# A change to a kernel

A Trainium2 kernel in raw Bass. Each change is traced through the code before it is run; then its result is given, and at the end why.

## The inputs

From the reference program:

~~~python
D_MODEL = 1024
BATCH = 1
SEQ = 512
DEPTH = 1
CHUNK = 64
N_MEM = 256
EPS = 1e-6
NEG_INF = -1e30
N_NORMS = 6
BRANCH_DIM = D_MODEL // 2
N_BRANCH = 3
HEAD_DIM = 64
A_Q_HEADS = BRANCH_DIM // HEAD_DIM
A_KV_HEADS = 2
A_GROUP = A_Q_HEADS // A_KV_HEADS
A_Q_DIM = A_Q_HEADS * HEAD_DIM
A_KV_DIM = A_KV_HEADS * HEAD_DIM
WINDOW = 128
WINDOW_CHUNKS = WINDOW // CHUNK
ATT_BLOCK = 128
SGU_CHUNK = 128
SGU_GROUPS = 4
SGU_DIM = BRANCH_DIM
SGU_GROUP_DIM = SGU_DIM // SGU_GROUPS
POOL_WINDOWS = (2, 4, 8, 16)
POOL_GROUPS = 4
POOL_DIM = BRANCH_DIM
POOL_GROUP_DIM = POOL_DIM // POOL_GROUPS
IN_SIZES = (A_Q_DIM, A_KV_DIM, A_KV_DIM, SGU_DIM, SGU_DIM, POOL_DIM, N_BRANCH * D_MODEL)
IN_DIM = A_Q_DIM + 2 * A_KV_DIM + 2 * SGU_DIM + POOL_DIM + N_BRANCH * D_MODEL
MEM_HEADS = 4
MEM_HEAD_DIM = 128
MEM_DIM = MEM_HEADS * MEM_HEAD_DIM
D_FF = 4 * D_MODEL
MLA_HEADS = 8
MLA_Q_RANK = 384
MLA_KV_RANK = 256
MLA_NOPE_DIM = 64
MLA_ROPE_DIM = 32
MLA_V_DIM = 64
FOX_HEADS = 8
def setup_inputs(seed=0):
    out = dict(first_inputs(seed))
    for name, value in second_inputs(seed + 1).items():
        if name != "x":
            out[name + "_2"] = value
    return out
def setup_inputs(seed=0):
    import zlib
    import numpy as np
    out = dict(_drawn_inputs(seed))
    spreads = {}
    factors = {'attn_sinks': 8.0,
     'b_ada_2': 8.0,
     'norm1_g_2': 8.0,
     'mla_qa_g_2': 8.0,
     'mla_kva_g_2': 8.0,
     'w_uq_2': 4.902,
     'mla_q_g_2': 8.0,
     'mla_k_g_2': 8.0,
     'fox_q_g_2': 8.0,
     'fox_k_g_2': 8.0,
     'b_f_2': 4.184,
     'norm2_g_2': 8.0}
    for name, (base, spread) in spreads.items():
        noise = np.random.default_rng([zlib.crc32(name.encode()), seed]).standard_normal(out[name].shape)
        drawn = base * np.exp(spread * noise) if base else spread * noise
        out[name] = __import__('jax').numpy.asarray(drawn.astype(out[name].dtype))
    for name, factor in factors.items():
        out[name] = (out[name] * factor).astype(out[name].dtype)
    return out
~~~

## The kernel

This version passes the check below. Parts that the changes do not touch are left out, as marked.

~~~python
import math
from contextlib import ExitStack
import numpy as np
import concourse.bass as bass
from concourse import mybir
F32 = mybir.dt.float32
U32 = mybir.dt.uint32
I32 = mybir.dt.int32
ALU = mybir.AluOpType
ACT = mybir.ActivationFunctionType
AX_X = mybir.AxisListType.X
P = 128
SEQ = 512
NT = SEQ // P
HALVES = 2
TH = NT // HALVES
W = TH * P
D = 1024
KB = D // P
N_MEM = 256
EPS = 1e-6
FAR = 1e30
FF_BLOCKS = 32
CH = 1024
RING = 5
ADA_RING = 8
TOPK = 16
HEADS = 8
N_KEYS = 128
QK = 96
FQK = 66
ROPE_HALF = 16
POOL_PAD = 16
CW = W + POOL_PAD
ROWS_PER_TILE = HEADS * TOPK
HALF_ROWS = TH * ROWS_PER_TILE
N_ROWS_ALL = NT * ROWS_PER_TILE
U_BUFS = 8
V_BUFS = 8
PH = 2
PAIR = PH * TOPK
PAIRS = HEADS // PH
GT = P // TOPK
V_LAG = PAIR + 8
V_HELD = 24
HELD_FROM = 8
CG = 32
N_CG = P // CG
PER_HEAD = TOPK // N_CG
PER_PAIR = PH * PER_HEAD
WIDE = N_CG * P
V_ALONE = N_ROWS_ALL - V_LAG
def v_place(n):
    m = n - V_ALONE
    if m < 0:
        return 0, n % V_BUFS, n // V_BUFS
    k = m % (U_BUFS + V_BUFS)
    if k < U_BUFS:
        return 1, k, N_ROWS_ALL // U_BUFS + m // (U_BUFS + V_BUFS)
    return 0, k - U_BUFS, V_ALONE // V_BUFS + m // (U_BUFS + V_BUFS)
def group_of(n):
    return PER_HEAD * (n % N_CG) + n % TOPK // N_CG
COLS = {}
# ... lines 64 to 68 left out
N_COLS = _at
ROWS = {}
# ... lines 71 to 74 left out
N_ROWS = _at
CST = {"ident": slice(0, 128), "mask_band": slice(128, 384), "mask_causal": slice(384, 896),
       "inv_freq": slice(896, 912), "iota": slice(912, 944), "tri": slice(944, 1072), "nibble": slice(1072, 1104),
       "place": slice(1104, 1112), "group": slice(1112, 1128)}
N_CST = 1128
STREAM = (("sgu_v", 4), ("pool_c", 4), ("sgu_u", 4), ("v_attn", 1), ("q_attn", 4), ("k_attn", 1),
          ("gate0", 8), ("branch0", 4), ("gate1", 8), ("branch1", 4), ("gate2", 8), ("branch2", 4),
          ("out", 8), ("kv_mem_k", 4), ("kv_mem_v", 4), ("q_mem", 4), ("o_mem", 4), ("up", 32), ("down", 32),
          ("cq_ckv", 5), ("misc", 1), ("fox_v", 4), ("uq", 3), ("ukv", 2), ("fox_q", 4), ("fox_k", 4), ("o2", 8), ("pq", 16))
N_CHUNKS = sum(n for _, n in STREAM)
FIRST_CHUNK = {}
# ... lines 86 to 89 left out
ORDER = [list(range(N_CHUNKS)),
         [c for c in range(N_CHUNKS) if not FIRST_CHUNK["kv_mem_k"] <= c < FIRST_CHUNK["q_mem"]]]
OUTS = (("ss0", 1), ("sgu_v", 2), ("ss_mem", 1), ("pool_c", 4), ("sgu_u", 4), ("v_attn", 2), ("q_attn", 4), ("k_attn", 1), ("sp", 4), ("pooled", 4),
        ("gate0", 8), ("branch0", 8), ("gate1", 8), ("branch1", 8), ("gate2", 8), ("branch2", 8), ("out", 8), ("ss1", 1),
        ("kv_mem_k", 4), ("ss2", 1), ("kv_mem_v", 2), ("q_mem", 4), ("o_mem", 8), ("ss3", 2), ("up", 32), ("down", 8), ("ss5", 1), ("mod_cols", 1), ("ss6", 1), ("mod_rows", 8),
        ("cq", 5), ("misc", 2), ("ss_latent", 2), ("fox_v", 2), ("uq", 4), ("ukv", 4), ("fox_q", 2), ("fox_k", 2), ("fcum", 1),
        ("kT", 4), ("qT", 4), ("fkT", 4), ("fqT", 4), ("x_tok", 4), ("o2", 4), ("ss_next", 1), ("h2T", 4), ("pq", 32))
ONCE = ("ss0", "ss_mem", "kv_mem_k", "kv_mem_v", "mod_cols", "mod_rows", "ss_next")
LIN = [{}, {}]
_at = 0
for _h in range(HALVES):
    for _name, _n in OUTS:
        if _h and _name in ONCE:
            continue
        LIN[_h][_name] = _at
        _at += _n
    LIN[_h]["end"] = _at
def ks_out(h, t):
    return (2 if h == 0 else 4 * h + 4 if h < HEADS - 1 else 4 * h + 2) + t
STAGES = ("norm0", "sgu", "qkv", "band", "sp", "branch0", "branch1", "branch2", "out", "norm1", "q_mem", "mem", "o_mem",
          "norm2", "up", "down", "norm3", "cq", "lat", "fox_qk", "turn", "mla", "fturn", "fox", "o2", "h2", "pq", "end")
MAGIC = 12582912.0
TWO_PI_A = 6.28125
TWO_PI_B = 0.0019350051879882812
TWO_PI_C = 2 * math.pi - TWO_PI_A - TWO_PI_B
class Steps:
    def __init__(self, eng, own):
        self.eng, self.own, self.count = eng, own, {}
    def __call__(self, ins, sem=None):
        sem = self.own if sem is None else sem
        n = self.count.get(sem.name, 0) + 1
        self.count[sem.name] = n
        ins.then_inc(sem, 1)
        self.eng.wait_ge(sem, n)
class Pace:
    HEAD, BOTH, TAIL, BEHIND = 2.6, 3.6, 1.9, 6.0
    def __init__(self):
        self.mark, self.lin = {}, []
    def at(self, hf, stage, part=0.0):
        a = self.mark[hf, stage]
        b = self.mark[hf, STAGES[STAGES.index(stage) + 1]] if stage != "end" else a
        return a + part * (b - a)
    def dot(self, n):
        if n >= HALF_ROWS:
            return math.inf
        first = self.mark[0, "pq"] + 12.0
        return first + self.HEAD * min(n, V_LAG) + self.BOTH * max(n - V_LAG, 0)
    def batch(self, b):
        i = N_CG * b + N_CG - 1
        if i >= HALF_ROWS - V_HELD:
            return math.inf
        last = HALF_ROWS - 1 - V_LAG
        return self.dot(V_LAG + min(i, last)) + max(i - last, 0) * self.TAIL + self.BEHIND
class Between:
    def __init__(self, work):
        self.work, self.next = work, next(work)
    def until(self, now):
        while self.next is not None and self.next <= now:
            self.next = next(self.work, None)
    def rest(self):
        while self.next is not None:
            self.next = next(self.work, None)
def attention_plan():
    plan = {}
    u = g = r = 0
    ro_prev = None
    for hf in range(HALVES):
        for kind, heads in (("band", 8), ("mem", 4), ("mla", 8), ("fox", 8)):
            units = []
            for tl in range(TH):
                t = TH * hf + tl
                for h in range(heads):
                    if kind == "band":
                        blocks = [tl, tl + 1] if t else [1]
                    elif kind == "mem":
                        blocks = [0, 1]
                    else:
                        blocks = list(range(t + 1))
                    units.append(dict(u=u, g=g, t=t, tl=tl, hf=hf, h=h, blocks=blocks, last=h == heads - 1))
                    u += 1
                g += 1
            n = len(units)
            ends = {}
            for i in range(n + 6):
                if 2 <= i <= n + 1:
                    units[i - 2]["r"] = r
                    r += 1
                if 3 <= i <= n + 2 and units[i - 3]["last"]:
                    ends[i + 2] = units[i - 3]
                if i in ends:
                    ends[i]["ro"], ends[i]["ro_prev"] = r, ro_prev
                    ro_prev = r
                    r += 1
            plan[hf, kind] = dict(units=units, heads=heads, dv=512 // heads, end=u, ends=ends)
    return plan
def build(nc, T, out):
    plan = attention_plan()
    pace = Pace()
    with ExitStack() as ctx:
        def sb(name, shape, dt=F32):
            return ctx.enter_context(nc.sbuf_tensor(name, shape, dt))
        def sem(name):
            return ctx.enter_context(nc.semaphore(name))
# ... lines 193 to 195 left out
        main = sb("main", [P, V0 + V_BUFS * D])
        def region(lo, *shape):
            n = int(np.prod(shape))
            v = main[:, lo:lo + n]
            if len(shape) == 2:
                return v.rearrange("p (a b) -> p a b", a=shape[0])
            if len(shape) == 3:
                return v.rearrange("p (a b c) -> p a b c", a=shape[0], b=shape[1])
            return v
# ... lines 205 to 281 left out
        def sm(n):
            at[0] += n
            return small[:, at[0] - n:at[0]]
# ... lines 285 to 303 left out
        dots = sb("dots", [P, 2, PAIR])
# ... lines 305 to 309 left out
        def h2_of(t):
            return h2_a[:, t, :] if t < TH else h2_b[:, t - TH, :]
        def row_of(hf, s):
            return mod[:, 2 + s, :] if hf == 0 else rows_b[:, s, :]
        kT_d = nc.dram_tensor("kT_d", (QK, HEADS, W), F32).ap()
        fkT_d = nc.dram_tensor("fkT_d", (FQK, HEADS, W), F32).ap()
        v_mla_d = nc.dram_tensor("v_mla_d", (P, TH, 512), F32).ap()
        v_fox_d = nc.dram_tensor("v_fox_d", (P, TH, 512), F32).ap()
        kmT_d = nc.dram_tensor("kmT_d", (P, 4, N_MEM), F32).ap()
        vm_d = nc.dram_tensor("vm_d", (P, 2, 512), F32).ap()
        rows_d = nc.dram_tensor("rows_d", (1, 3 * D), F32).ap()
        x2_d = nc.dram_tensor("x2_d", (P, TH, D), F32).ap()
        psum = [ctx.enter_context(nc.psum_tensor(f"bank{i}", [P, 512], F32)) for i in range(8)]
# ... lines 323 to 335 left out
        S = {n: sem(n) for n in names}
# ... lines 337 to 342 left out
        def _(sp):
            w = T["w_stream"]
            done = [0]
            def weights(hf, first, last):
                for c in ORDER[hf]:
                    if first <= c < last:
                        n = done[0]
                        if n >= RING:
                            sp.wait_ge(S["w_used"], n - RING + 1)
                        sp.dma_start(ring[:, n % RING, :], w[c]).then_inc(w_landed[n % RING], 16)
                        done[0] += 1
            sp.dma_start(cols[:, :], T["cols"]).then_inc(S["cols_in"], 16)
            o2, pq = FIRST_CHUNK["o2"], FIRST_CHUNK["pq"]
            for hf in range(HALVES):
                if hf == 0:
                    weights(0, 0, o2 + RING - 1)
                else:
# ... lines 360 to 377 left out
                    for h in range(HEADS):
                        sp.wait_ge(S["s_ready"], mla[HEADS + h]["u"] + 1)
                        sp.dma_start(kT[0:FQK, h, 0:W], fkT_d[:, h, :]).then_inc(S["fox_back"], 16)
                    sp.wait_ge(S["av_done"], plan[1, "mla"]["end"])
                    sp.dma_start(v_mla[:, 0:TH, :], v_fox_d).then_inc(S["vfox_back"], 16)
                sp.wait_ge(S["av_done"], plan[hf, "fox"]["end"])
                if hf == 0:
                    sp.wait_ge(S["mla_saved"], 32)
# ... lines 386 to 402 left out
            for t in range(NT):
                sp.wait_ge(S["y_ready"], t + 1)
                sp.dma_start(out[t * P:(t + 1) * P, :], x_back[:, t, :] if t < TH else x_tok[:, t - TH, :]).then_inc(S["stored"], 16)
            sp.wait_ge(S["stored"], 16 * NT)
        @block.gpsimd
        def _(gp):
# ... lines 409 to 430 left out
            def gather(rows_buf, table, slot, where, landed):
                gp.indirect_dma_start(rows_buf[:, slot, :], None, table,
                                      bass.IndirectOffsetOnAxis(ap=where, axis=0)).then_inc(landed[slot], 16)
            def gather_u(n):
                t, j = n // ROWS_PER_TILE, n % ROWS_PER_TILE
                if j % TOPK == 0:
                    gp.wait_ge(S["routed"], n // TOPK + 1)
                if n == 0:
                    gp.wait_ge(S["h2_ready"], TH)
                    gp.wait_ge(S["rows_saved"], 16)
                if n >= U_BUFS:
                    gp.wait_ge(S["u_used"], n - U_BUFS + 1)
                gather(u_rows, T["peer_u"], n % U_BUFS, idx[:, t % 2, j:j + 1], u_landed)
# ... lines 444 to 467 left out
        def _(pe):
# ... lines 469 to 474 left out
            EARLY, LATE, FIRST = 4.0, 5.0, 4.0
            def tick(us):
                clock[0] += us
                if experts_now[0] is not None:
                    experts_now[0].until(clock[0] - LATE)
            def fill():
                if experts_now[0] is not None:
                    experts_now[0].until(clock[0] + EARLY)
            def mmw(o, lhsT, rhs, **kw):
                ins = pe.matmul(o, lhsT, rhs, **kw)
                if release[0]:
                    ins.then_inc(S["w_used"], release[0])
                    release[0] = 0
                return ins
            def take():
                c = chunk[0]
                chunk[0] += 1
                pe.wait_ge(w_landed[c % RING], 16 * (c // RING + 1))
                return ring[:, c % RING, :]
            def bank():
                n = lin[0] - 3
                if n > 0:
                    pe.wait_ge(S["lin_evacuated"], n)
                lin[0] += 1
                return psum[(lin[0] - 1) % 4]
            def results(ins, n=1):
                ins.then_inc(S["lin_ready"], n)
                pace.lin += [clock[0]] * n
            def linear_fm(src, n_chunks, kb=KB, first_wait=None):
                for c in range(n_chunks):
                    w = take()
                    for m in range(KB // kb):
                        b = bank()
                        for k in range(kb):
                            if first_wait is not None and c == 0 and m == 0:
                                first_wait(k)
                            last = mmw(b[:, 0:W], w[:, (m * kb + k) * P:(m * kb + k + 1) * P], src[:, k, :],
# ... lines 512 to 515 left out
            def tok_chunks(banks, src, c0, c1, n_chunks, width, kb=KB, first_wait=None):
                for c in range(c0, c1):
                    w = take()
                    for kk in range(kb // n_chunks):
                        k = c * (kb // n_chunks) + kk
                        if first_wait is not None:
                            first_wait(k)
                        for t in range(TH):
# ... lines 524 to 528 left out
            def linear_tok(src, n_chunks, width, kb=KB, first_wait=None):
                banks = [bank() for _ in range(TH)]
                results(tok_chunks(banks, src, 0, n_chunks, n_chunks, width, kb, first_wait), TH)
            norms = [0]
            sq_seen = [0]
            def sums(nb, first=0, sq=sqT):
                b = bank()
                for k in range(nb):
                    sq_seen[0] += 1
                    pe.wait_ge(S["sq_ready"], sq_seen[0])
                    for t in range(TH):
                        last = mm(b[:, t:t + 1], sq[:, first + k, t * P:(t + 1) * P], ones[:, 0:1],
                                  start=k == 0 and t == 0, stop=k == nb - 1, skip_group_check=True)
                results(last)
            def spread():
                norms[0] += 1
                fill()
                pe.wait_ge(S["diag_ready"], norms[0])
                mm(rbc, ones[:, :], diag[:, :, :], start=True, stop=True).then_inc(S["rbc_ready"], 1)
            def norm():
                sums(KB)
                spread()
                clock[0] += 8.0
                fill()
            h_seen = [0]
            def h_block(k):
                pe.wait_ge(S["h_ready"], h_seen[0] + k + 1)
            def attend(hf, kind, each, q_of, k_of, v_of):
# ... lines 557 to 559 left out
                def turned_room(r):
                    if r >= 2:
                        pe.wait_ge(S["pt_copied"], r - 1)
                for i in range(n + 6):
# ... lines 564 to 580 left out
                    if 3 <= i <= n + 2:
# ... lines 582 to 586 left out
                        for j, kb_ in enumerate(x["blocks"]):
                            last = mm(o_bank[:, x["h"] * dv:(x["h"] + 1) * dv], probsT[:, u % 2, j * P:(j + 1) * P],
                                      v_of(x, kb_), start=j == 0, stop=j == len(x["blocks"]) - 1)
                        last.then_inc(S["av_done"], 1)
                    if i in ends:
# ... lines 592 to 597 left out
                    tick(each)
                pe.wait_ge(S["pt_copied"], ends[max(ends)]["ro"] + 1)
            def turn_idx(k):
                pe.wait_ge(S["e_ready"], k + 1)
                if k >= 1:
                    pe.wait_ge(S["wide_ready"], PH * k)
                for h in range(PH):
                    last = mm(turn_bank[:, h * TOPK:(h + 1) * TOPK], placed_e[:, h * P:(h + 1) * P], cst[:, CST["group"]],
                              start=True, stop=True)
                last.then_inc(S["idx_turned"], 1)
            def turn_w(k):
                pe.wait_ge(S["w_ready"], k + 1)
                pe.wait_ge(S["idxT_ready"], k + 1)
                for h in range(PH):
                    last = pe.transpose(turn_bank[:, (h + 1) * P:(h + 2) * P], placed_w[:, h * P:(h + 1) * P], ident)
                last.then_inc(S["w_turned"], 1)
            def combine(b):
                for s in range(N_CG):
                    second, slot, before = v_place(N_CG * b + s)
                    pe.wait_ge((v_landed, u_landed)[second][slot], 16 * (before + 1))
                h, i = divmod(b, PER_HEAD)
                t, q = divmod(b, CG)
                if i == 0:
                    pe.wait_ge(S["wide_ready"], h + 1)
                if q == 0 and t >= 1:
                    pe.wait_ge(S["y_freed"], t)
                for half in range(2):
                    for s in range(N_CG):
                        lo = h % PH * WIDE + i * P + s * CG
                        second, slot, _ = v_place(N_CG * b + s)
                        last = mm(y_bank[half][s * CG:(s + 1) * CG, :], w_wide[:, lo:lo + CG],
                                  (v_rows, u_rows)[second][:, slot, half * 512:(half + 1) * 512],
                                  start=q == 0, stop=q == CG - 1, skip_group_check=True)
                last.then_inc(S["v_used"], 1)
            def experts():
                for k in range(NT * PAIRS):
                    b = PER_PAIR * k
                    if k == 0:
                        yield pace.dot(8)
                        turn_idx(0)
                        yield pace.batch(0) - 8.0
                        turn_w(0)
                    for q in range(PER_PAIR):
                        ends_half = (k + 1) % (TH * PAIRS) == 0
                        if q == (4 if ends_half else 1) and k + 1 < NT * PAIRS:
                            yield math.inf if ends_half else pace.batch(b + q) - 1.0
                            turn_idx(k + 1)
                        if q == PER_PAIR - 1 and k + 1 < NT * PAIRS:
                            yield pace.batch(b + q) - 1.0
                            turn_w(k + 1)
                        yield pace.batch(b + q) + (FIRST if (b + q) % CG == 0 else 0.0)
                        combine(b + q)
            def dense(hf):
                def mark(stage):
                    pace.mark[hf, stage] = clock[0]
                mark("norm0")
                if hf == 0:
                    pe.wait_ge(S["consts_in"], 16)
                    pe.wait_ge(S["ones_ready"], 2)
                    norm()
                mark("sgu")
                linear_tok(hT, 4, 512, first_wait=h_block)
                if hf == 0:
                    sums(KB)
                linear_fm(hT, 4)
                if hf == 0:
                    spread()
                linear_fm(hT, 4)
                mark("qkv")
                linear_tok(hT, 1, P)
                linear_fm(hT, 5)
                h_seen[0] += KB
                mark("band")
                pe.wait_ge(S["q_zero"], hf + 1)
                if hf:
                    pe.wait_ge(S["prev_ready"], 1)
                attend(hf, "band", 2.0,
                       lambda x: q1T[:, x["h"], x["tl"] * P:(x["tl"] + 1) * P],
                       lambda x, k0, nk: k1T[:, k0:k0 + nk],
                       lambda x, b: v1[:, b, x["h"] // 4 * 64:x["h"] // 4 * 64 + 64])
                mark("sp")
# ... lines 679 to 700 left out
                linear_fm(merged, 8)
                mark("norm1")
                norm()
                if hf == 0:
                    pe.wait_ge(S["mem_ready"], KB)
# ... lines 706 to 769 left out
                mark("lat")
                def linear_latent(first, nb, width):
                    ws = []
                    for half in range(2):
# ... lines 774 to 798 left out
                def heads_fm(src, width):
                    for j in range(HEADS // 2):
                        b = bank()
                        for q in range(2):
                            for t in range(TH):
                                last = pe.transpose(b[0:width, (q * TH + t) * P:(q * TH + t + 1) * P], src[:, t, 2 * j + q, :], ident)
                        results(last)
                    tick(6.0)
# ... lines 807 to 856 left out
                if hf == 0:
                    experts_now[0] = Between(experts())
                pe.wait_ge(S["lin_evacuated"], LIN[hf]["pq"])
                pe.wait_ge(S["sub_in"], 16 * (hf + 1))
                def key_scores(h):
                    pe.wait_ge(S["lin_evacuated"], LIN[hf]["pq"] + ((2, 6)[h] if h < 2 else 4 * h))
                    for t in range(TH):
                        b = bank()
                        for p in range(2):
                            last = mm(b[:, p * P:(p + 1) * P], qpT[:, (2 * h + p) % KB, t * P:(t + 1) * P],
                                      sub_keys[:, 2 * h + p, :], start=True, stop=True)
                        results(last)
                    tick(1.0)
# ... lines 870 to 882 left out
        def _(ac):
            lin = [0]
            def ready(n=1, between=True):
                lin[0] += n
                if between:
                    experts_now.until(pace.lin[lin[0] - 1])
                ac.wait_ge(S["lin_ready"], lin[0])
                return psum[(lin[0] - 1) % 4]
            def evac(dst, func=ACT.Copy, width=512, rows_=P, src=None, **kw):
                b = ready()
                s = b[0:rows_, 0:width] if src is None else src(b)
                ac.activation(dst, s, func, **kw).then_inc(S["lin_evacuated"], 1)
            def squares(src_of, nb, wait=None, sq=sqT):
                for k in range(nb):
                    if wait is not None:
                        wait(k)
                    ac.activation(sq[:, k, :], src_of(k), ACT.Square).then_inc(S["sq_ready"], 1)
            norms = [0]
            def norm_std(width, std=std):
                norms[0] += 1
                b = ready(between=False)
                if norms[0] > 1:
                    ac.wait_ge(S["diag_ready"], norms[0] - 1)
                ac.activation(std, b[:, 0:TH], ACT.Sqrt, scale=1.0 / width, bias=eps[:, 0:1]).then_inc(S["lin_evacuated"], 1)
# ... lines 907 to 937 left out
            def gate_exp(k):
                ac.wait_ge(S["gate_arg"], k + 1)
                g = gate_w[:, k % 2, :]
                ac.activation(g, g, ACT.Exp).then_inc(S["gate_exp"], 1)
            def gelu(k):
                ac.wait_ge(S["u_used"], PAIR * (k + 1))
                ac.activation(dots[:, k % 2, :], dots[:, k % 2, :], ACT.Gelu_apprx_tanh).then_inc(S["gl_ready"], 1)
            def widen(h):
                k = h // PH
# ... lines 947 to 957 left out
            def experts():
                for k in range(NT * PAIRS):
                    b = PER_PAIR * k
                    yield pace.dot(PAIR * k + 20)
                    gate_exp(k)
                    yield pace.dot(PAIR * k + PAIR - 1) + 3.0
                    gelu(k)
                    yield pace.batch(b - 1) if b % (TH * CG) else pace.batch(b) - 6.0
                    widen(PH * k)
                    yield pace.batch(b) - 2.0
                    widen(PH * k + 1)
            experts_now = Between(experts())
            def until(hf, stage, part=0.0):
                if hf:
                    experts_now.until(pace.at(hf, stage, part))
# ... lines 973 to 1024 left out
                def z_evac(k):
                    b = ready()
                    ac.activation(sqT[:, k, :], b[:, 0:W], ACT.Square).then_inc(S["sq_ready"], 1)
                    ac.activation(zT[:, k, :], b[:, 0:W], ACT.Copy).then_inc(S["lin_evacuated"], 1)
                def residual_squares(k):
                    squares(lambda b: xT[:, b, :], KB, wait=lambda b: ac.wait_ge(S["x_ready"], KB * (3 * hf + k) + b + 1))
# ... lines 1031 to 1095 left out
                def tok_squares(n, src, width):
                    if n >= 1:
                        ac.wait_ge(S["tok_ss"], 4 * hf + n)
                    ac.wait_ge(S["lin_evacuated"], lin[0])
                    ac.activation(sq_tok[:, 0:TH * HEADS * width].rearrange("p (a d) -> p a d", d=width), src, ACT.Square)\
                      .then_inc(S["tok_std"], 1)
                def tok_std(n, width):
                    ac.wait_ge(S["tok_ss"], 4 * hf + n + 1)
                    ac.activation(r_tok, ss_tok, ACT.Sqrt, scale=1.0 / width, bias=eps[:, 0:1]).then_inc(S["tok_std"], 1)
# ... lines 1105 to 1130 left out
                def heads_fm(dst, width, cut):
                    for j in range(HEADS // 2):
                        evac(dst[0:width, 2 * j:2 * j + 2, cut], src=lambda b: b[0:width, :].rearrange("p (a b) -> p a b", a=2))
# ... lines 1134 to 1177 left out
                def key_scores(h):
                    for t in range(TH):
                        evac(score_of[TH * hf + t][:, 2 * h * P:2 * (h + 1) * P], width=2 * P)
# ... lines 1181 to 1194 left out
        def _(ve):
            st = Steps(ve, S["dve_own"])
            norms = [0]
            def evacuated(n):
                experts_now.until(pace.lin[n - 1])
                ve.wait_ge(S["lin_evacuated"], n)
            def spread(sums_out, std=std, rstd=rstd):
                norms[0] += 1
                ve.wait_ge(S["lin_evacuated"], sums_out + 1)
                st(ve.reciprocal(rstd, std))
                st(ve.tensor_tensor(diag[:, :, :], ident.unsqueeze(1).to_broadcast([P, TH, P]),
                                    rstd.unsqueeze(2).to_broadcast([P, TH, P]), ALU.mult), S["diag_ready"])
                ve.wait_ge(S["rbc_ready"], norms[0])
            def scale_blocks(dst, src, gain, nb, sem_):
                for k in range(nb):
                    st(ve.scalar_tensor_tensor(dst[:, k, :], src[:, k, :], gain[:, k:k + 1], rbc, ALU.mult, ALU.mult), sem_)
            def residual(gain, sums_out):
                spread(sums_out)
                for k in range(KB):
                    st(ve.scalar_tensor_tensor(zT[:, k, :], zT[:, k, :], gain[:, k:k + 1], rbc, ALU.mult, ALU.mult))
                    st(ve.tensor_tensor(xT[:, k, :], xT[:, k, :], zT[:, k, :], ALU.add), S["x_ready"])
            def attend(hf, kind):
# ... lines 1217 to 1220 left out
                for i in range(n + 5):
                    until(hf, kind, i / (n + 6))
                    if i < n:
# ... lines 1224 to 1230 left out
                        if kind == "band":
                            st(ve.tensor_tensor_reduce(out=s[:, 0:nk], in0=s[:, 0:nk], in1=cst[:, CST["mask_band"]][:, 256 - nk:256],
                                                       scale=1.0, scalar=3.0e38, op0=ALU.add, op1=ALU.min, accum_out=mx[:, pr, h:h + 1]))
                            st(ve.tensor_tensor(low, mx[:, pr, h:h + 1], rows[:, ROWS["sinks"]][:, h:h + 1], ALU.min), S["neg_ready"])
                        elif kind == "mem":
                            st(ve.tensor_reduce(low, s[:, 0:nk], axis=AX_X, op=ALU.min), S["neg_ready"])
                        else:
                            st(ve.tensor_tensor_reduce(out=s[:, 0:nk], in0=s[:, 0:nk], in1=causal, scale=1.0, scalar=3.0e38,
                                                       op0=ALU.add, op1=ALU.min, accum_out=low), S["neg_ready"])
                        if x["last"] and kind == "band":
                            st(ve.tensor_tensor(sink_e[:, pr, :], neg_m[:, pr, :], rows[:, ROWS["sinks"]], ALU.subtract), S["sink_arg"])
                    if i in ends:
                        x = ends[i]
                        g, pr = x["g"], x["g"] % 2
                        ve.wait_ge(S["av_done"], x["u"] + 1)
                        if kind == "band":
                            ve.wait_ge(S["sink_exp"], x["t"] + 1)
                            st(ve.tensor_tensor(row_sum[:, pr, :], row_sum[:, pr, :], sink_e[:, pr, :], ALU.add))
                        st(ve.reciprocal(row_sum[:, pr, 0:heads], row_sum[:, pr, 0:heads]))
                        if x["ro_prev"] is not None:
                            ve.wait_ge(S["pt_ready"], x["ro_prev"] + 1)
                        st(ve.tensor_tensor(o_tok.rearrange("p (h d) -> p h d", h=heads),
                                            o_bank[:, :].rearrange("p (h d) -> p h d", h=heads),
                                            row_sum[:, pr, 0:heads].unsqueeze(2).to_broadcast([P, heads, dv]), ALU.mult), S["o_normed"])
            def top16(vals, v_out, i_out):
                st(ve.max(v_out[:, 0:8], vals))
                st(ve.max_index(i_out[:, 0:8], v_out[:, 0:8], vals))
                st(ve.match_replace(vals, v_out[:, 0:8], vals, -3.0e38))
                st(ve.max(v_out[:, 8:16], vals))
                st(ve.max_index(i_out[:, 8:16], v_out[:, 8:16], vals))
            def route(n):
                t, h = n // HEADS, n % HEADS
                hf = t // TH
                hs = slice(h * TOPK, (h + 1) * TOPK)
                best = best_v[:, h % PH * TOPK:(h % PH + 1) * TOPK]
                ve.wait_ge(S["lin_evacuated"], LIN[hf]["pq"] + ks_out(h, t % TH) + 1)
                for p in range(2):
                    if p:
                        yield
                    k = 2 * h + p
                    top16(score_of[t][:, k * P:(k + 1) * P], top_v[:, p * TOPK:(p + 1) * TOPK], top_i[:, p * TOPK:(p + 1) * TOPK])
                yield
                c3 = cand[:, :].rearrange("p (i j) -> p i j", i=TOPK)
                st(ve.tensor_tensor(c3, top_v[:, 0:TOPK].unsqueeze(2).to_broadcast([P, TOPK, TOPK]),
                                    top_v[:, TOPK:].unsqueeze(1).to_broadcast([P, TOPK, TOPK]), ALU.add))
                st(ve.max(best[:, 0:8], cand[:, :]))
                st(ve.max_index(best_i[:, 0:8], best[:, 0:8], cand[:, :]))
                yield
                st(ve.match_replace(cand[:, :], best[:, 0:8], cand[:, :], -3.0e38))
                st(ve.max(best[:, 8:16], cand[:, :]))
                st(ve.max_index(best_i[:, 8:16], best[:, 8:16], cand[:, :]))
                yield
                st(ve.tensor_tensor(best_hi[:, :].rearrange("p (a k) -> p a k", a=2), best_i[:, :].unsqueeze(1).to_broadcast([P, 2, TOPK]),
                                    nibble.rearrange("p (a k) -> p a k", a=2), ALU.bitwise_and))
                oh = onehot[:, :].rearrange("p (a k i) -> p a k i", a=2, i=TOPK)
                def per_entry(v):
                    return v.rearrange("p (a i) -> p a i", a=2).unsqueeze(2).to_broadcast([P, 2, TOPK, TOPK])
                st(ve.tensor_tensor(oh, best_hi[:, :].rearrange("p (a k) -> p a k", a=2).unsqueeze(3).to_broadcast([P, 2, TOPK, TOPK]),
                                    per_entry(cst[:, CST["iota"]]), ALU.is_equal))
                st(ve.tensor_tensor(oh, oh, per_entry(top_i[:, :]), ALU.mult))
                yield
                st(ve.reduce_sum(e_f, onehot[:, :].rearrange("p (k i) -> p k i", i=TOPK), axis=AX_X))
                st(ve.scalar_tensor_tensor(idx[:, t % 2, hs], e_f[:, 0:TOPK], float(N_KEYS), e_f[:, TOPK:], ALU.mult, ALU.add), S["routed"])
            def place_each(v):
                return v.rearrange("p (h s) -> p h s", h=PH).unsqueeze(2).to_broadcast([P, PH, GT, TOPK])
            place_b = place.unsqueeze(1).unsqueeze(3).to_broadcast([P, PH, GT, TOPK])
            def spread_out(v):
                return v.rearrange("p (h a s) -> p h a s", h=PH, a=GT)
            def gather_lists(k):
                if k >= 1:
                    ve.wait_ge(S["idx_turned"], k)
                t, c = k // PAIRS, k % PAIRS * PAIR
                st(ve.tensor_tensor(spread_out(placed_e[:, :]), place_each(idx[:, t % 2, c:c + PAIR]), place_b, ALU.mult), S["e_ready"])
                b3 = best_v[:, :].rearrange("p (h s) -> p h s", h=PH)
                st(ve.tensor_tensor(gate_w[:, k % 2, :].rearrange("p (h s) -> p h s", h=PH), b3,
                                    b3[:, :, 0:1].to_broadcast([P, PH, TOPK]), ALU.subtract), S["gate_arg"])
            def turned_idx(k):
                ve.wait_ge(S["idx_turned"], k + 1)
                if k >= 4:
                    ve.wait_ge(S["v_used"], PER_PAIR * (k - 3))
                st(ve.tensor_copy(idx_v[:, k % 4, :], turn_bank[:, 0:PAIR]), S["idxT_ready"])
            def dot(n):
                t, j = n // ROWS_PER_TILE, n % PAIR
                ve.wait_ge(u_landed[n % U_BUFS], 16 * (n // U_BUFS + 1))
                st(ve.tensor_tensor_reduce(out=u_rows[:, n % U_BUFS, :], in0=u_rows[:, n % U_BUFS, :], in1=h2_of(t), scale=1.0,
                                           scalar=0.0, op0=ALU.mult, op1=ALU.add, accum_out=dots[:, n // PAIR % 2, j:j + 1]), S["u_used"])
            def weigh(k):
                ve.wait_ge(S["gate_exp"], k + 1)
                g3 = gate_w[:, k % 2, :].rearrange("p (h s) -> p h s", h=PH)
                st(ve.reduce_sum(gsum, g3, axis=AX_X))
                st(ve.reciprocal(gsum, gsum))
                st(ve.tensor_tensor(g3, g3, gsum.unsqueeze(2).to_broadcast([P, PH, TOPK]), ALU.mult))
                ve.wait_ge(S["gl_ready"], k + 1)
                st(ve.tensor_tensor(w_tok[:, :], dots[:, k % 2, :], gate_w[:, k % 2, :], ALU.mult))
                if k >= 1:
                    ve.wait_ge(S["w_turned"], k)
                st(ve.tensor_tensor(spread_out(placed_w[:, :]), place_each(w_tok[:, :]), place_b, ALU.mult), S["w_ready"])
            def finish(t):
                ve.wait_ge(S["v_used"], CG * (t + 1))
                for half in range(2):
                    hs = slice(half * 512, (half + 1) * 512)
                    st(ve.tensor_tensor(h2_of(t)[:, hs], y_bank[half][:, :], gate2[:, hs], ALU.mult),
                       S["y_freed"] if half else None)
            def add_back(t):
                if t < TH:
                    ve.wait_ge(S["x2_back"], 16)
                x = x_back[:, t, :] if t < TH else x_tok[:, t - TH, :]
                st(ve.tensor_tensor(x, x, h2_of(t), ALU.add), S["y_ready"])
            def experts():
                for hf in range(HALVES):
                    n0, r0, k0 = hf * HALF_ROWS, hf * TH * HEADS, hf * TH * PAIRS
                    yield pace.dot(n0) - 12.0
                    for r in (r0, r0 + 1):
                        for _ in route(r):
                            yield pace.dot(n0)
                    gather_lists(k0)
                    routing = None
                    for n in range(n0, n0 + HALF_ROWS):
                        k, j = n // PAIR, n % PAIR
                        yield pace.dot(n)
                        dot(n)
                        if j == 6 and k > k0:
                            weigh(k - 1)
                        if j % TOPK == 6 and n // TOPK + 2 < r0 + TH * HEADS:
                            routing = route(n // TOPK + 2)
                        if j % TOPK >= 6 and routing is not None:
                            yield pace.dot(n) + 1.3
                            next(routing, None)
                        if j == 24:
                            turned_idx(k)
                        if j == PAIR - 2 and k + 1 < k0 + TH * PAIRS:
                            for _ in routing:
                                pass
                            gather_lists(k + 1)
                        if hf and n == n0 + HELD_FROM + V_HELD + 10:
                            finish(1)
                            add_back(0)
                            add_back(1)
                        if n == n0 + ROWS_PER_TILE + V_LAG + 4:
                            finish(TH * hf)
                            if hf:
                                add_back(TH)
                    yield pace.dot(n0 + HALF_ROWS - 1) + 6.0
                    weigh(k0 + TH * PAIRS - 1)
                finish(3)
                add_back(3)
            experts_now = Between(experts())
            def until(hf, stage, part=0.0):
                if hf:
                    experts_now.until(pace.at(hf, stage, part))
            def dense(hf):
                lin = LIN[hf]
                if hf == 0:
                    ve.wait_ge(S["cols_in"], 16)
                    ve.wait_ge(S["consts_in"], 16)
                    ve.wait_ge(S["x_in"], 16)
                    spread(lin["ss0"])
                    scale_blocks(hT, xT, cols[:, COLS["g0"]], KB, S["h_ready"])
                    ve.wait_ge(S["sig_c"], 1)
                    st(ve.tensor_tensor(silu_c, silu_c, cols[:, COLS["c"]], ALU.mult), S["silu_ready"])
                    st(ve.memset(cT[:, :, 0:POOL_PAD], 0.0))
                else:
                    ve.wait_ge(S["lin_evacuated"], LIN[0]["end"])
# ... lines 1394 to 1398 left out
                st(ve.memset(q1T[0:64, 4:8, :], 0.0), S["q_zero"])
                until(hf, "sgu")
                ve.wait_ge(S["sgu_back" if hf else "sgu_in"], 48)
                st(ve.memset(w_spT[64:P, :, 0:64], 0.0), S["wsp_ready"])
                until(hf, "sgu", 0.4)
                if hf == 0:
                    spread(lin["ss_mem"])
                    scale_blocks(memT, memT, cols[:, COLS["g_mem"]], KB, S["mem_ready"])
                for t in range(TH):
# ... lines 1408 to 1410 left out
                    st(ve.reduce_sum(rstd[:, t:t + 1], sq, axis=AX_X), S["v_sq_ready"])
                until(hf, "sgu", 0.7)
                if hf == 0:
                    evacuated(lin["pool_c"] + 4)
                    st(ve.tensor_copy(c_prev[:, :, :], cT[:, :, W:CW]))
                    ve.wait_ge(S["cnt_in"], 16)
                for g in range(4):
                    until(hf, "sgu", 0.7 + 0.07 * g)
                    evacuated(lin["pool_c"] + g + 1)
                    src = cT[:, g, :]
                    for lvl in range(g + 1):
                        dst = (pool_a, pool_b)[lvl % 2]
                        sh = 1 << lvl
                        lo = 2 * sh - 1
                        st(ve.tensor_tensor(dst[:, lo:], src[:, lo:], src[:, lo - sh:CW - sh], ALU.add))
                        src = dst
                    lo = POOL_PAD
# ... lines 1428 to 1533 left out
                st(ve.scalar_tensor_tensor(fl, fl, 0.0, fb, ALU.min, ALU.subtract), S["fl_ready"])
                def head_norm(n, v, gain, dd, done=None):
                    ve.wait_ge(S["tok_std"], 8 * hf + 2 * n + 1)
                    st(ve.reduce_sum(ss_tok, sq_tok[:, 0:TH * HEADS * dd].rearrange("p (a d) -> p a d", d=dd), axis=AX_X), S["tok_ss"])
                    ve.wait_ge(S["tok_std"], 8 * hf + 2 * n + 2)
                    st(ve.reciprocal(r_tok, r_tok))
                    st(ve.tensor_tensor(v, v, r_tok.unsqueeze(2).to_broadcast([P, TH * HEADS, dd]), ALU.mult))
                    st(ve.tensor_tensor(v, v, rows[:, ROWS[gain]].unsqueeze(1).to_broadcast([P, TH * HEADS, dd]), ALU.mult), done)
# ... lines 1542 to 1544 left out
                    def times(dst, a, trig):
                        for t in range(TH):
                            tr = trig.rearrange("p (t d) -> p t d", t=NT)[:, TH * hf + t, :].unsqueeze(1).to_broadcast([P, HEADS, ROPE_HALF])
                            st(ve.tensor_tensor(dst[:, t, :, :], a[:, t, :, :], tr, ALU.mult))
# ... lines 1549 to 1600 left out
def _chunks_fm(w, kb=KB):
    K, N = w.shape
    blocks = w.reshape(K // P, P, N // P, P).transpose(2, 1, 0, 3)
    blocks = blocks.reshape(N // P, P, K)
    if K <= CH:
        m = CH // K
        return blocks.reshape(N // P // m, m, P, K).transpose(0, 2, 1, 3).reshape(-1, P, CH)
    return blocks.reshape(N // P, P, K // CH, CH).transpose(0, 2, 1, 3).reshape(-1, P, CH)
def _chunks_tok(w, pad=0):
    K, N = w.shape
    per = CH // N
    if pad:
        a = w.reshape(K // P, P, N).transpose(1, 0, 2).reshape(1, P, K // P * N)
        return np.concatenate([a, np.zeros((1, P, CH - a.shape[2]), w.dtype)], axis=2)
    if N * (K // P) < CH or CH % N:
        a = w.reshape(K // P, P, N)
        return np.concatenate([a, np.zeros((K // P, P, CH - N), w.dtype)], axis=2) if N < CH else a
    return w.reshape(K // P // per, per, P, N).transpose(0, 2, 1, 3).reshape(-1, P, CH)
def lay_out(i):
# ... lines 1620 to 1651 left out
    band = np.where((kc <= qc) & (kc >= qc - 2), 0.0, FAR)
    causal = np.where(np.arange(SEQ)[None] <= r + SEQ - P, 0.0, FAR)
    inv_freq = (np.float32(10000.0) ** (-np.arange(0, 32, 2, dtype=np.float32) / np.float32(32))).astype(np.float32)
    cst = np.concatenate([np.eye(P), band, causal, np.tile(inv_freq, (P, 1)),
                          np.tile(np.concatenate([16 * np.arange(16), np.arange(16)]), (P, 1)),
# ... lines 1657 to 1659 left out
    cst[:, CST["nibble"]] = np.tile(np.repeat(np.array([240, 15], np.uint32), 16).view(np.float32), (P, 1))
# ... lines 1661 to 1674 left out
def kernel(**inputs):
    import concourse.bacc as bacc
    from concourse.bass_utils import run_bass_kernel_spmd
    nc = bacc.Bacc("TRN2", target_bir_lowering=False, num_devices=1)
    arrays = lay_out(inputs)
    T = {n: nc.dram_tensor("in_" + n, a.shape, mybir.dt.from_np(a.dtype), kind="ExternalInput").ap() for n, a in arrays.items()}
    out = nc.dram_tensor("out", (SEQ, D), F32, kind="ExternalOutput").ap()
    build(nc, T, out)
    r = run_bass_kernel_spmd(nc, [{"in_" + n: a for n, a in arrays.items()}], core_ids=[0])
    return np.asarray(r.results[0]["out"]).reshape(1, SEQ, D)
~~~

## The check

Each version is built for the chip and then run in the instruction-level simulator with its race detector on. The run must end, and the outputs must be finite and agree with the reference within bounds. A version can fail by a data race, a semaphore race, a deadlock, NaN or inf, wrong values, a read of memory that it has not written, or a refusal by the build. The simulator fills memory that was never written with NaN and refuses most reads of bytes that still belong to an earlier tile.

## Change 1, to the kernel above

~~~diff
--- before.py
+++ after.py
@@ -122,18 +122,42 @@
         ins.then_inc(sem, 1)
         self.eng.wait_ge(sem, n)
 class Pace:
-    HEAD, BOTH, TAIL, BEHIND = 2.6, 3.6, 1.9, 6.0
+    HEAD, TAIL, BEHIND = 3.2, 1.9, 6.0
+    LINEAR, ATTEND, BUSY, NORM = 3.9, 3.0, 4.4, 6.0
+    SPACE = dict.fromkeys(STAGES, LINEAR) | dict.fromkeys(("band", "mem", "mla", "fox"), ATTEND) | \
+        dict.fromkeys(("sgu", "lat", "fox_qk", "turn", "h2"), BUSY) | dict.fromkeys(("norm1", "norm2", "norm3"), NORM)
     def __init__(self):
-        self.mark, self.lin = {}, []
+        self.mark, self.lin, self.dots = {}, [], []
     def at(self, hf, stage, part=0.0):
         a = self.mark[hf, stage]
         b = self.mark[hf, STAGES[STAGES.index(stage) + 1]] if stage != "end" else a
         return a + part * (b - a)
+    def plan_dots(self):
+        m = self.mark
+        spans = [("pq", 53.0)]
+        for s, nxt in zip(STAGES[1:], STAGES[2:]):
+            spans.append((s, 16.0 if s.startswith("norm") else 65.0 if s == "pq" else m[0, nxt] - m[0, s]))
+        first = m[0, "pq"] + 12.0
+        self.dots = [first + self.HEAD * n for n in range(V_LAG)]
+        last = first + sum(us for _, us in spans) - 36.0
+        steps, t = [], first
+        for s, us in spans:
+            lo, hi = max(t, self.dots[-1]), min(t + us, last)
+            if hi > lo:
+                steps.append((lo, hi, (hi - lo) / self.SPACE[s]))
+            t += us
+        total, todo, done = sum(n for _, _, n in steps), HALF_ROWS - V_LAG, 0.0
+        for lo, hi, n in steps:
+            share = n * todo / total
+            while len(self.dots) < HALF_ROWS and len(self.dots) - V_LAG + 1 <= done + share + 1e-6:
+                self.dots.append(lo + (hi - lo) * (len(self.dots) - V_LAG + 1 - done) / share)
+            done += share
     def dot(self, n):
         if n >= HALF_ROWS:
             return math.inf
-        first = self.mark[0, "pq"] + 12.0
-        return first + self.HEAD * min(n, V_LAG) + self.BOTH * max(n - V_LAG, 0)
+        if not self.dots:
+            self.plan_dots()
+        return self.dots[n]
     def batch(self, b):
         i = N_CG * b + N_CG - 1
         if i >= HALF_ROWS - V_HELD:
@@ -640,10 +664,10 @@
                     for q in range(PER_PAIR):
                         ends_half = (k + 1) % (TH * PAIRS) == 0
                         if q == (4 if ends_half else 1) and k + 1 < NT * PAIRS:
-                            yield math.inf if ends_half else pace.batch(b + q) - 1.0
+                            yield math.inf if ends_half else pace.batch(b + q) + EARLY - 1.0
                             turn_idx(k + 1)
                         if q == PER_PAIR - 1 and k + 1 < NT * PAIRS:
-                            yield pace.batch(b + q) - 1.0
+                            yield pace.batch(b + q) + EARLY - 1.0
                             turn_w(k + 1)
                         yield pace.batch(b + q) + (FIRST if (b + q) % CG == 0 else 0.0)
                         combine(b + q)
@@ -1349,7 +1373,7 @@
                         k, j = n // PAIR, n % PAIR
                         yield pace.dot(n)
                         dot(n)
-                        if j == 6 and k > k0:
+                        if j == 3 and k > k0:
                             weigh(k - 1)
                         if j % TOPK == 6 and n // TOPK + 2 < r0 + TH * HEADS:
                             routing = route(n // TOPK + 2)
@@ -1366,7 +1390,8 @@
                             finish(1)
                             add_back(0)
                             add_back(1)
-                        if n == n0 + ROWS_PER_TILE + V_LAG + 4:
+                        if n == n0 + ROWS_PER_TILE + V_LAG + 2:
+                            yield pace.batch(CG * (1 + TH * hf) - 1) + 7.0
                             finish(TH * hf)
                             if hf:
                                 add_back(TH)
~~~

### Trace

1. Hunks in order.
 - `Pace`: constants replaced, `SPACE` and `plan_dots` added, `dot(n)` now reads a list. This moves build-time interleaving on PE, ACT and DVE; no buffer or bank is renamed.
 - PE `experts`: the yields before `turn_idx(k + 1)` and `turn_w(k + 1)` grow by `EARLY` = 4.0. Touches `turn_bank`, `idx_turned`, `w_turned`.
 - DVE `experts`: `weigh(k - 1)` moves from `j == 6` to `j == 3`. Touches `dots`, `gate_w`, `w_tok`, `placed_w`, `w_ready`.
 - DVE `finish(TH * hf)` moves from offset +4 to +2 behind a new yield. Touches `y_bank`, `h2_of`, `y_freed`.

2. Does `plan_dots` evaluate? `SPACE` uses class-level names in plain expressions, no comprehension, so scoping is legal. `zip(STAGES[1:], STAGES[2:])` gives "sgu" to "pq". For norms and "pq" the conditional avoids `m[0, "end"]`; the others read marks of half 0 up to "pq". The old `dot` also needed `self.mark[0, "pq"]` at its first call, and the PE creates `Between(experts())` in `dense(0)` for exactly that use. Some `mark` calls are in omitted lines, but `at` already needs neighbouring stages to exist.

3. Does the list reach 256? `HALF_ROWS` = 2*128 = 256, `V_LAG` = 32+8 = 40. The first loop gives 40 entries. `todo` = 216; the shares sum to 216, and the `+ 1e-6` admits the last entry. 40+216 = 256, so `self.dots[255]` exists. Entries rise within each span and from span to span. For `batch`, `last` = 215, so the index `V_LAG + min(i, last)` is at most 255. No index error.

4. Constants: `PER_HEAD` = 4, `PER_PAIR` = 8, `PAIR` = 32. Batch b ends at row i = 4b+3 and, up to i = 215, is timed dot(40+i)+6. `batch(57)` is finite (231 < 232); `batch(58)` is inf, as before.

5. `weigh(k - 1)` at j=3: are its inputs on the way? It waits `gate_exp` k, `gl_ready` k and, for k-1 ≥ 1, `w_turned` k-1. `gelu(k-1)` needs `u_used` 32k; DVE has by then issued and waited for dot(32k+3), so the count is 32k+4. First trip k=1: after dot(35); needs 32. Middle k=5: after dot(163); needs 160. Last in the loop k=15: after dot(483); needs 480. Satisfied.
 `w_turned` k-1 comes from `turn_w(k-2)`, placed on PE before batch 8(k-3)+7 and behind combine 8(k-3)+6, whose last row is 32k-69. At lag 40 that goes with u row 32k-29, far below 32k+3. No cycle from counts.

6. Overwrites through that move: dot(32k+3) writes `dots[:, k % 2, :]`, while `weigh(k-1)` reads `(k-1) % 2`. `gather_lists(k+1)` at j=30 writes `gate_w[(k+1)%2]` after `weigh(k-1)` read it. Both are DVE instructions completed by `st`. `placed_w` is rewritten only after the `w_turned` wait. No race.

7. ACT timing against it: `gelu(k-1)` is placed at dot(32k-1)+3, `weigh(k-1)` at dot(32k+3). The gap is four spacings less 3, formerly seven times 3.6 less 3, about 22. With spacings near 3 to 4.4 it is about 9 to 15. Could ACT's dense stream block on DVE work behind `weigh` before reaching `gelu`? That needs an ACT stretch of about 9 µs without an `until`. `ready()` calls `until(pace.lin[...])` for each result; `norm_std` does not, and the waits on `x_ready` run through `residual_squares`. The norms have spacing weight 6.0, which widens the gap there. The ACT stage calls are partly omitted; no printed pair blocks.

8. `turn_w(k+1)` on PE: yield batch(8k+7)+3 = dot(32k+71)+9. `fill` looks 4 ahead, so it can be issued at clock dot(32k+71)+5. Its partner `weigh(k+1)` now sits at dot(32k+67), formerly 32k+70. Previously `fill` could issue at dot(32k+71)+1. This margin grows from about one spacing to four plus 5 µs.

9. `turn_idx(k+1)`: yield batch(8k+1)+3; by `tick` (5 behind) it is issued at the latest near dot(32k+47)+14. DVE's `turned_idx(k+1)` is at dot(32k+56), nine spacings later, about 27 µs at 3.0. The margin is near 13. Its waits: `e_ready` k+2 from `gather_lists(k+1)` at dot(32k+30), and `wide_ready` 2(k+1) from widens placed at batch(8k)-2 or earlier. The latter precedes batch(8k+1)-1, the earliest `fill` clock. Closed by these offsets, unless the normalised spacing is far below 3.

10. `finish(0)`: n = 128+40+2 = 170. The yield is batch(31)+7 = dot(167)+13. It waits `v_used` 32, so combine(31) must be reachable. Its rows 124 to 127 need v row 127, at lag 40 beside u row 167; after dot(170) `u_used` = 171 permits u rows to 178. `turn_w(4)` precedes combine(31) and needs `weigh(4)` at dot(163) and `turned_idx(4)` at dot(152). Both precede on DVE.

11. Is combine(31) issued on PE before DVE blocks? k=3, q=7: `turn_w(4)` is yielded at batch(31)+3, so by `tick` alone combine(31) appears at clock ≥ batch(31)+8, while DVE may place `finish(0)` at now ≥ batch(31)+7. This is a 1 µs window. Within it PE holds combine(31) until its next tick. A cycle then needs PE to wait, before that tick, on DVE dense work behind `finish(0)`: for example an attention iteration that waits for `o_normed`. A `fill` between batch-1 and the window removes it. Elsewhere PE's iteration i mostly consumes DVE iterations already past. The clock values depend on omitted lines, so this is possible but narrow.

12. Dots after it: the generator holds dot(171) until dot(167)+13, at spacings of 3.0 about 1 µs late. Dot(n) depends through Pool on v slots freed eight rows back: combine of row n-49, placed at dot(n-8)+6, plus the tick's lateness, near 8 in the linear stages, and FIRST 4 at the first of a tile. Eight spacings, 24 or more, cover this. `gather_v` is partly omitted.

13. Second half: batch(95) has i = 383 ≥ 232, so the new yield is inf, like every dot there; only `rest()` passes it. Order: `finish(2)` after dot(426), needing `v_used` 96. combine(95) needs v row 383, beside u row 423; `u_used` = 427 permits 434. `turn_w(12)` needs `weigh(12)` at dot(419). Satisfied. `finish(1)` at n=298 is untouched and stays earlier, so `y_freed` counts keep their order.

14. PSUM: `y_bank` reads in `finish` follow `v_used`; combine at q=0 waits `y_freed`. `turn_bank` is still guarded by `idxT_ready`, `wide_ready` and `w_turned`. The PSUM page of the Trainium skill says two engines in one bank × quadrant at once raise a collision; these waits are unchanged, so none is introduced.

15. Weighing: no wait was removed and no operand is new, so races and wrong values are unlikely. The only real exposure is a build-time order that cycles: step 11's window first, step 7's narrower gap second. Neither is shown to occur. The riskiest placement is `finish(0)`, covered by `yield pace.batch(CG * (1 + TH * hf) - 1) + 7.0` except for that one microsecond. The forecast is a pass, with deadlock as the alternative.

Verdict before the run: it passes the check (chance of passing: 69 in 100).

### Result

The version deadlocked.

~~~text
DeadlockException: Deadlock detected!
simulate(): machine quiescent with 23 timeline(s) still parked — deadlock:
  Core 0: PE waits for ACT, ACT waits for PE.
  Core 0: PE is stuck at I-10525 (Matmult, kernel.py:612): pt_copied (Sem152) is 96 and must be >= 97. ACT I-14104 (Activation, kernel.py:956) would add 1, but comes 5 instructions after I-14097, where ACT is stuck; 31 more instructions would add to it.
  Core 0: ACT is stuck at I-14097 (EventSemaphore, just before kernel.py:978): w_turned (Sem182) is 5 and must be >= 6. PE I-10542 (Matmult, kernel.py:636) would add 1, but comes 13 instructions after I-10525, where PE is stuck; 10 more instructions would add to it.
  Core 0: DVE is stuck at I-17832 (CustomDveAnt, kernel.py:1262): s_ready (Sem148) is 88 and must be >= 89. PE I-10529 (Matmult, kernel.py:594) would add 1, but comes 3 instructions after I-10525, where PE is stuck;
~~~

## Why change 1 failed

Another version passed the same check. Against the failing version:

~~~diff
--- before.py
+++ after.py
@@ -666,8 +666,8 @@
                         if q == (4 if ends_half else 1) and k + 1 < NT * PAIRS:
                             yield math.inf if ends_half else pace.batch(b + q) + EARLY - 1.0
                             turn_idx(k + 1)
-                        if q == PER_PAIR - 1 and k + 1 < NT * PAIRS:
-                            yield pace.batch(b + q) + EARLY - 1.0
+                        if q == PER_PAIR - 2 and k + 1 < NT * PAIRS:
+                            yield pace.batch(b + q) + 2.0
                             turn_w(k + 1)
                         yield pace.batch(b + q) + (FIRST if (b + q) % CG == 0 else 0.0)
                         combine(b + q)
@@ -1312,7 +1312,6 @@
                 st(ve.tensor_tensor(oh, best_hi[:, :].rearrange("p (a k) -> p a k", a=2).unsqueeze(3).to_broadcast([P, 2, TOPK, TOPK]),
                                     per_entry(cst[:, CST["iota"]]), ALU.is_equal))
                 st(ve.tensor_tensor(oh, oh, per_entry(top_i[:, :]), ALU.mult))
-                yield
                 st(ve.reduce_sum(e_f, onehot[:, :].rearrange("p (k i) -> p k i", i=TOPK), axis=AX_X))
                 st(ve.scalar_tensor_tensor(idx[:, t % 2, hs], e_f[:, 0:TOPK], float(N_KEYS), e_f[:, TOPK:], ALU.mult, ALU.add), S["routed"])
             def place_each(v):
@@ -1373,7 +1372,7 @@
                         k, j = n // PAIR, n % PAIR
                         yield pace.dot(n)
                         dot(n)
-                        if j == 3 and k > k0:
+                        if j == 2 and k > k0:
                             weigh(k - 1)
                         if j % TOPK == 6 and n // TOPK + 2 < r0 + TH * HEADS:
                             routing = route(n // TOPK + 2)
~~~

PE and ACT block each other during half 1's "mla" attention. PE waits for `pt_copied` >= 97. By `attention_plan`, r = 96 is unit 4 of half 1's "mla", whose `o_bank` matmul comes at i = 7. ACT would add that increment, but five instructions earlier it waits for `w_turned` >= 6. Line 978 less the 24 lines added above it is 954, among the omitted lines 947 to 957 of `widen`, and the sixth count belongs to k = 5, so to `widen(10)`. Only `turn_w(5)` supplies the sixth, and PE has it 13 instructions after its stuck matmul.

The order comes from the yields. ACT places `widen(10)` (k = 5, b = 40) at `pace.batch(b - 1)`, which is batch(39). PE's `turn_w(5)` (k = 4, q = 7) moved from batch(39) - 1 to batch(39) + 3. `tick` runs work only when `clock[0] - LATE` reaches it, so clock batch(39) + 8, formerly + 4. ACT can therefore stop for `w_turned` while PE still has attention iterations to issue that need ACT's later copies.

Hunk 1 puts `turn_w` at q = 6, batch(38) + 2, or the first `tick` from batch(38) + 7; batch(38) itself lies four dot spacings before batch(39). Hunk 3 likely supports it by bringing `weigh` forward. This removes the cycle at its cause, though through modelled margins, since no new wait is added.

The rule, from code and message: each engine's waits run in program order. On a chip (not run) these unsatisfiable waits would hang too, as the Trainium skill's page on debugging hangs describes.

The trace in hindsight. Step 8 went wrong by what it left out. It compared `turn_w(k+1)` only with its producer, `weigh(k+1)`, and for that side concluded correctly "This margin grows from about one spacing to four plus 5 µs." Delaying PE's work helps against a producer and hurts against a consumer. The consumer side on ACT was never checked, although step 9 checked a consumer for `turn_idx`.

ACT's `yield pace.batch(b - 1) if b % (TH * CG) else pace.batch(b) - 6.0` is printed directly before `widen(PH * k)`. Setting it beside the new `pace.batch(b + q) + EARLY - 1.0` and `LATE` = 5.0 gives ACT at batch(39) and PE as late as batch(39) + 8.

Step 11 even computed that + 8, but matched it only with DVE's `finish(0)` and called the exposure one microsecond. Step 15 then rested on that, so its "The only real exposure" and its choice of `finish(0)` as the riskiest placement were false. Step 12, which did not cause this failure, overstated its slack: `batch` times a combine by the last row of its four, so the combine of row n-49 can be placed as late as dot(n-6)+6, which leaves six spacings and not eight. In the passing version `turn_w(4)` comes by batch(30) + 7, so the tick-only window of step 11 closes; the `weigh` gap of step 7 is narrower still, at `j == 2`.

To carry over. When a change delays work in a build-time interleaving of in-order engines, compare its latest placement, with the tick's lateness added, with the placement of the engine that waits for its semaphore, as well as with its producers.
